# A change to a kernel

A Trainium2 kernel in raw Bass. Each change is traced through the code before it is run; then its result is given, and at the end why.

## The inputs

From the reference program:

~~~python
D_MODEL = 1024
BATCH = 1
SEQ = 1024
DEPTH = 1
HEAD_DIM = 64
ROPE_THETA = 10000.0
NORM_EPS = 1e-6
NEG_INF = -1e30
BIG = 1e4
NSA_HEADS = 8
NSA_KV_HEADS = 2
NSA_GROUP = NSA_HEADS // NSA_KV_HEADS
CMP_BLOCK = 32
CMP_STRIDE = 16
CMP_HIDDEN = 256
SLC_BLOCK = 64
SLC_TOPN = 8
SLC_LOCAL = 2
WINDOW = 512
NSA_QCHUNK = 64
DSA_HEADS = 8
IDX_HEADS = 4
IDX_DIM = 64
DSA_TOPK_MAX = 256
DSA_QCHUNK = 128
D_FF = -(-8 * D_MODEL // (3 * 256)) * 256
IN_SPLIT = (
    NSA_HEADS * HEAD_DIM,
    NSA_KV_HEADS * HEAD_DIM,
    NSA_KV_HEADS * HEAD_DIM,
    NSA_KV_HEADS * HEAD_DIM,
    NSA_KV_HEADS * HEAD_DIM,
    NSA_KV_HEADS * HEAD_DIM,
    NSA_KV_HEADS * HEAD_DIM,
    3 * NSA_HEADS,
    DSA_HEADS * HEAD_DIM,
    HEAD_DIM,
    HEAD_DIM,
    IDX_HEADS * IDX_DIM,
    IDX_DIM,
    IDX_HEADS,
    2 * D_MODEL,
)
D_IN = sum(IN_SPLIT)
kernel_name = 'hybrid_nsa_dsa_gated_block'
_drawn_inputs = setup_inputs
def setup_inputs(seed: int = 0) -> dict:
    key = jax.random.key(seed)
    ks = jax.random.split(key, 17)
    f32 = jnp.float32
    def w(k, shape, fan_in):
        return jax.random.normal(k, shape, f32) * fan_in ** -0.5
    def gain(k, shape):
        return 1.0 + 0.05 * jax.random.normal(k, shape, f32)
    return {
        'x': jax.random.normal(ks[0], (BATCH, SEQ, D_MODEL), f32),
        'norm_mix': gain(ks[1], (DEPTH, D_MODEL)),
        'w_in': w(ks[2], (DEPTH, D_MODEL, D_IN), D_MODEL),
        'cmp_pos_k': 0.1 * jax.random.normal(ks[3], (DEPTH, CMP_BLOCK, HEAD_DIM), f32),
        'cmp_w1_k': w(ks[4], (DEPTH, CMP_BLOCK * HEAD_DIM, CMP_HIDDEN), CMP_BLOCK * HEAD_DIM),
        'cmp_w2_k': w(ks[5], (DEPTH, CMP_HIDDEN, HEAD_DIM), CMP_HIDDEN),
        'cmp_pos_v': 0.1 * jax.random.normal(ks[6], (DEPTH, CMP_BLOCK, HEAD_DIM), f32),
        'cmp_w1_v': w(ks[7], (DEPTH, CMP_BLOCK * HEAD_DIM, CMP_HIDDEN), CMP_BLOCK * HEAD_DIM),
        'cmp_w2_v': w(ks[8], (DEPTH, CMP_HIDDEN, HEAD_DIM), CMP_HIDDEN),
        'w_branch_nsa': w(ks[9], (DEPTH, NSA_HEADS * HEAD_DIM, D_MODEL), NSA_HEADS * HEAD_DIM),
        'w_branch_dsa': w(ks[10], (DEPTH, DSA_HEADS * HEAD_DIM, D_MODEL), DSA_HEADS * HEAD_DIM),
        'w_out': w(ks[11], (DEPTH, D_MODEL, D_MODEL), D_MODEL),
        'norm_ffn': gain(ks[12], (DEPTH, D_MODEL)),
        'w_gate': w(ks[13], (DEPTH, D_MODEL, D_FF), D_MODEL),
        'w_up': w(ks[14], (DEPTH, D_MODEL, D_FF), D_MODEL),
        'w_down': w(ks[15], (DEPTH, D_FF, D_MODEL), D_FF),
        'norm_final': gain(ks[16], (D_MODEL,)),
    }
def setup_inputs(seed=0):
    import zlib
    import numpy as np
    out = dict(_drawn_inputs(seed))
    spreads = {}
    factors = {'norm_mix': 3.323, 'cmp_pos_k': 8.0, 'cmp_pos_v': 3.856, 'norm_ffn': 3.703}
    for name, (base, spread) in spreads.items():
        noise = np.random.default_rng([zlib.crc32(name.encode()), seed]).standard_normal(out[name].shape)
        drawn = base * np.exp(spread * noise) if base else spread * noise
        out[name] = __import__('jax').numpy.asarray(drawn.astype(out[name].dtype))
    for name, factor in factors.items():
        out[name] = (out[name] * factor).astype(out[name].dtype)
    return out
~~~

## The kernel

This version passes the check below. Parts that the changes do not touch are left out, as marked.

~~~python
from contextlib import ExitStack
import numpy as np
from concourse import mybir
F32 = mybir.dt.float32
F32R = mybir.dt.float32r
BF16 = mybir.dt.bfloat16
I32 = mybir.dt.int32
ALU = mybir.AluOpType
ACT = mybir.ActivationFunctionType
X = mybir.AxisListType.X
P = 128
HD = 64
NEG = -1e30
BIG = 1e4
EPS = 1e-6
def nth(keys):
    return {k: n + 1 for n, k in enumerate(keys)}
def hybrid_block(nc, A, out, scratch):
    _, S, D = A["x"].shape
    FF = A["w_gate"].shape[2]
    NT, KT, FT = S // P, D // P, FF // P
    HALF, HT = S // 2, S // 2 // P
    H, KV, G = 8, 2, 4
# ... lines 24 to 26 left out
    SLC, NSLC, TOPN = 64, S // 64, 8
    CSTR, CBLK = 16, 32
    NW = (S - CBLK) // CSTR + 1
# ... lines 30 to 32 left out
    (_, o_kc, _, _, _, o_kwn, _, _, o_qb, o_kb, _, _, _, _, o_gm) = off
# ... lines 34 to 44 left out
    def sem(name):
        return ctx.enter_context(nc.semaphore(name))
    def sb(stack, name, shape, dt=F32):
        return stack.enter_context(nc.sbuf_tensor(name, shape, dt))
    base, mix = ExitStack(), ExitStack()
# ... lines 50 to 53 left out
    v_b = sb(mix, "v_b", [P, NT, HD])
    TK = list(range(TOPK // P, NT))
# ... lines 56 to 65 left out
    v_slc = sb(mix, "v_slc", [P, NT, KV * HD])
# ... lines 67 to 72 stand in the diff
    bit_flip = sb(mix, "bit_flip", [P, 8], I32)
    bit_try = sb(mix, "bit_try", [P, 8], I32)
# ... lines 75 to 87 left out
    RAW, RING = 2, 4
    def ring_memory(stack, tag):
        raw = [sb(stack, f"{tag}_raw{n}", [P, 1024]) for n in range(RAW)]
        pairs = [[sb(stack, f"{tag}_{part}{n}", [P, 1024], F32R) for part in ("hi", "lo")] for n in range(RING)]
# ... lines 92 to 110 left out
    att = ExitStack()
    with ExitStack() as s:
        w2c = [sb(s, f"cmp_w2_{n}", [P, HH, 2, HD]) for n in "kv"]
        posc = [sb(s, f"cmp_pos_{n}", [P, CBLK]) for n in "kv"]
# ... lines 115 to 146 stand in the diff
    lower = sb(work, "lower_index", [P, NSLC, NSLC])
# ... lines 148 to 153 stand in the diff
    NF = FT // 2
    late = ExitStack()
# ... lines 156 to 179 left out
        ma = sb(s, "ma", [P, HALF])
        mb = sb(s, "mb", [P, HALF])
# ... lines 182 to 188 left out
        mTh = sb(s, "mTh", [P, KT, S], F32R)
        mTl = sb(s, "mTl", [P, KT, S], F32R)
        squares = sb(s, "squares", [P, D])
        mf = [sb(s, f"merged{n}", [P, HALF]) for n in range(2)]
        gl = [sb(s, f"gates{n}", [P, 2, HALF]) for n in range(2)]
# ... lines 194 to 206 left out
    psA = ctx.enter_context(nc.psum_tensor("psA", [P, 4, 512], F32))
    psT = ctx.enter_context(nc.psum_tensor("psT", [P, 4, 512], F32))
    psA2, psT2 = (ps[:].rearrange("p (a b) c -> p a (b c)", a=2) for ps in (psA, psT))
# ... lines 210 to 248 left out
    for n, (q, b, part) in enumerate(dadds):
# ... lines 250 to 254 left out
        mine = [a for a in dadds if a[0] == q]
# ... lines 256 to 260 left out
    TURN_T = {0: [(b, 0) for b in ("T1", "T3", "B22")], 1: [(b, 1) for b in ("T1", "T3", "B22")],
              2: [("T2", 0), ("T4", 0)], 3: [(b, 2) for b in ("T1", "T3", "B22")],
              4: [("T2", 1), ("T4", 1)] + [(b, 3) for b in ("T1", "T3", "B22")],
# ... lines 264 to 273 stand in the diff
            self.gone = []
# ... lines 275 to 306 left out
    w2 = Ring("w2", items2, free2, raw2, hi2, lo2)
# ... lines 308 to 320 left out
    units = [("dsa", i, h) for i in range(NT) for h in range(H)]
    ND = len(units)
# ... lines 323 to 337 stand in the diff
    def cmp_tile(u, stage):
# ... lines 339 to 341 left out
        return None
# ... lines 343 to 356 stand in the diff
            groups6.append(("ck", 0, 0))
# ... lines 358 to 374 stand in the diff
    sq_done, var_done, sd_done, xs_done = sem("sq"), sem("var"), sem("sd"), sem("xs")
# ... lines 376 to 383 left out
    g_stored = [sem(f"g_stored{n}") for n in range(2)]
    bs_done, rank_done = sem("blk_score_done"), sem("rank_done")
    dve_seq, pool_seq = sem("dve_seq"), sem("pool_seq")
    tk_done = sem("topk_bias")
    cw_in, pos_in, cx_k, cx_v = sem("cw_in"), sem("pos_in"), sem("cx_k"), sem("cx_v")
# ... lines 389 to 391 left out
    s_ps, s_done, p_done = sem("s_ps"), sem("s_done"), sem("p_done")
# ... lines 393 to 399 stand in the diff
    o_ps, h_done = sem("o_ps"), sem("h_done")
# ... lines 401 to 425 left out
    for n in range(len(items1)):
        if n < NCH:
            ch, a = n // 4, n % 4
# ... lines 429 to 435 stand in the diff
        frees += 3
# ... lines 437 to 452 left out
    def tok(i):
# ... lines 454 to 482 stand in the diff
    def _(sp):
# ... lines 484 to 547 left out
        for k in range(2, 2 * NT):
# ... lines 549 to 555 left out
            if k == CK_AT // 8 + 1:
                sp.wait_ge(t_dve, dve_took["ck", 0, 0])
                for a in ("win", "slc"):
# ... lines 559 to 576 stand in the diff
        load_gates(0)
# ... lines 578 to 583 stand in the diff
                w2.load(sp, n)
            if m >= 2:
                sp.wait_ge(m_done, m - 1)
# ... lines 587 to 701 left out
    def _(pool):
        total = [0]
        def made(ins):
            ins.then_inc(consts, 1)
            total[0] += 1
            pool.wait_ge(consts, total[0])
# ... lines 708 to 713 stand in the diff
        select(causal[:, S - P:S], ALU.is_ge, NEG, 0, 1, [[-1, P]])
        made(pool.memset(winb[:], 0.0))
# ... lines 716 to 719 left out
        def rope_cos(q):
# ... lines 721 to 728 left out
            for col, n in ROPED[c]:
                w = n * HD
                last = nc.gpsimd.tensor_tensor(heads(roped(q, col, w), n), heads(zs[q % 2][:, col:col + w], n),
# ... lines 732 to 741 left out
                w1.split_lo(pool, n)
# ... lines 743 to 764 stand in the diff
            seq[0] += 1
            pool.wait_ge(pool_seq, seq[0])
# ... lines 767 to 777 left out
        def block_bias(i):
            n, w = 2 * (i + 1), P * (i + 1)
            pool.wait_ge(rank_done, i - TOPN // 2 + 1)
            pool.wait_ge(s_done, ND + 16 * i)
# ... lines 782 to 784 left out
            then(last)
            for a in range(KV):
# ... lines 787 to 792 stand in the diff
                nc.gpsimd.tensor_tensor(c_s[:], c_s[:], c_st[:, 0, :].unsqueeze(2).to_broadcast([P, H, 64]), ALU.subtract)\
# ... lines 794 to 801 left out
                    block_scores(i)
# ... lines 803 to 816 stand in the diff
            w2.split_lo(pool, n)
# ... lines 818 to 842 left out
    def _(act):
        a_ = nc.scalar
# ... lines 845 to 955 left out
        for g in range(G_STEPS):
# ... lines 957 to 959 left out
# ... lines 960 to 965 stand in the diff
                ps = psT[:, g6["ch", 0, 0] % 2, :].rearrange("p (n a g w) -> p n a g w", n=2, a=HH, g=KV)
                a_.activation(hid_k[:].rearrange("p a (g w) -> p a g w", g=KV), ps[:, 0], ACT.Gelu_apprx_tanh)
                for r in range(2):
                    last = a_.activation(hid_v[:, :, :, r, :], ps[:, 1], ACT.Gelu_apprx_tanh)
                last.then_inc(t_act, 1)
            if u - 1 == CK_AT:
                act.wait_ge(t_ps, g6["ck", 0, 0] + 1)
# ... lines 973 to 978 stand in the diff
                act.wait_ge(t_ps, g6["cp", i, 0] + 1)
# ... lines 980 to 1018 stand in the diff
# ... lines 1019 to 1125 left out
    def _(pe):
        def three(ps, pairs, start=True, stop=True):
            for n, ((ah, al), (bh, bl)) in enumerate(pairs):
# ... lines 1129 to 1131 left out
                mm = pe.matmul(ps, al, bh, start=False, stop=last)
            return mm
        def turn4(bank, blocks):
# ... lines 1135 to 1141 stand in the diff
                kind, i, g = groups1[n - 4]
# ... lines 1143 to 1212 left out
        for g in range(G_STEPS):
# ... lines 1214 to 1222 left out
            three(psA[:, g % 4, :], [((hi[:, k, :], lo[:, k, :]), (xTh[:, k, half], xTl[:, k, half]))
                                     for k in range(KT)]).then_inc(g_ps, 1)
        pe.wait_ge(g_out, G_STEPS)
        pe.wait_ge(zt_out, len(turned))
        def group(key):
            n = g6[key]
            if n >= 2:
# ... lines 1230 to 1261 stand in the diff
                    pe.wait_ge(kT_in, 32)
                if u >= 2:
                    pe.wait_ge(s_done, u - 1)
                k0, n = keys_of(a, i)
                cols = slice(P * k0, P * (k0 + n))
                if a == "dsa":
                    if h == 0:
                        pe.wait_ge(q_in[i % 2], 16 * (i // 2 + 1))
                    mm = scores(psA2[:, u % 2, :], qt[i % 2][:, h, :], kbT[:, 0, cols], kbT[:, 1, cols], n)
                else:
                    if a == "win" and h == 0:
                        pe.wait_ge(q_in[i % 2], 16 * ((NT + i) // 2 + 1))
# ... lines 1274 to 1294 stand in the diff
                for n, done in ((0, cx_k), (1, cx_v)):
                    pe.wait_ge(done, 8)
# ... lines 1297 to 1325 left out
            if i is not None:
                pe.wait_ge(cp_done, i + 1)
                turn4(group(("cp", i, 0)), [c_p[:, 2 * n:2 * n + 2, :].rearrange("p a w -> p (a w)") for n in range(4)])\
                    .then_inc(t_ps, 1)
            i = cmp_tile(u, C_OUT)
            if i is not None:
                pe.wait_ge(t_act, act_took["cp", i, 0])
                bank = group(("co", i, 0))
# ... lines 1334 to 1347 stand in the diff
            for g in range(2):
# ... lines 1349 to 1453 left out
        last = 3
# ... lines 1455 to 1467 left out
    def _(dve):
        v_ = nc.vector
# ... lines 1470 to 1474 left out
        def then(ins):
            ins.then_inc(dve_seq, 1)
            seq[0] += 1
            dve.wait_ge(dve_seq, seq[0])
# ... lines 1479 to 1635 left out
        def block_compare(i):
            dve.wait_ge(bs_done, i - TOPN // 2 + 1)
            for a in range(KV):
# ... lines 1639 to 1641 left out
                last = v_.tensor_tensor(cmp_b[:, a], other, own, ALU.is_equal)
            return signal(last)
        def block_tied(i):
            dve.wait_ge(dve_seq, compared[i])
            for a in range(KV):
                last = v_.tensor_tensor(cmp_b[:, a], cmp_b[:, a], lower[:], ALU.mult)
# ... lines 1648 to 1655 left out
        def unit_scores(u):
# ... lines 1657 to 1660 left out
            elif a == "slc" and 2 * (i + 1) > TOPN:
                bias = slcb[:, h // G, 0:w]
                dve.wait_ge(sb_done, i - TOPN // 2 + 1)
            elif a == "dsa" and i in sc_at:
                bias = score_of(i)
# ... lines 1666 to 1674 stand in the diff
            dve.wait_ge(p_done, units.index((a, i, H - 1)) + 1)
            return signal(v_.reciprocal(psum_r[:, BR[a], i, :], psum_p[:, BR[a], i, :]))
        def row_gate(a, i):
# ... lines 1678 to 1698 stand in the diff
            if n > 2:
# ... lines 1700 to 1705 stand in the diff
                then(v_.memset(vbd[:], 0.0))
                dve.wait_ge(ck_hi, 1)
                bank = psT[:, g6["ck", 0, 0] % 2, :]
                v_.tensor_tensor(kcm[:, :, 1, :], bank[:, 0:P].rearrange("p (g w) -> p g w", g=KV),
                                 kcm[:, :, 0, :].bitcast(F32), ALU.subtract)
                for g in range(KV):
                    for r in range(2):
                        rows = slice(HD * r, HD * (r + 1))
                        last = v_.tensor_copy(vbd[rows, g, HD * r:HD * (r + 1)], bank[rows, P + HD * g:P + HD * (g + 1)])
                last.then_inc(t_dve, 1)
            if cmp_tile(u, C_BIAS) is not None:
# ... lines 1717 to 1730 stand in the diff
                cmp_max(cmp_tile(u, C_MAX))
# ... lines 1732 to 1739 left out
            if i is not None and i >= TOPN // 2:
                compared[i] = block_tied(i)
# ... lines 1742 to 1773 stand in the diff
            v_.tensor_scalar(hstat[:, r, 1, c], hstat[:, r, 0, c], 1.0 / D, EPS, ALU.mult, ALU.add).then_inc(hv_done, 1)
# ... lines 1775 to 1995 left out
    half = HD // 2
# ... lines 1997 to 2018 left out
~~~

## The check

Each version is built for the chip and then run in the instruction-level simulator with its race detector on. The run must end, and the outputs must be finite and agree with the reference within bounds. A version can fail by a data race, a semaphore race, a deadlock, NaN or inf, wrong values, a read of memory that it has not written, or a refusal by the build. The simulator fills memory that was never written with NaN and refuses most reads of bytes that still belong to an earlier tile.

## Change 1, to the kernel above

~~~diff
--- before.py
+++ after.py
@@ -67,6 +67,8 @@
     with ExitStack() as s:
         xsq = sb(s, "x_squares", [P, D])
     v_win = sb(mix, "v_win", [P, NT, KV * HD])
+    zero = sb(mix, "zero", [P, HD])
+    sb(mix, "skip_values", [P, 2496])
     nsa_gate = sb(mix, "nsa_gate", [P, NT, 3 * H])
     iw = sb(mix, "iw", [P, NT, IH])
     bit_cur = sb(mix, "bit_cur", [P, 8], I32)
@@ -115,32 +117,35 @@
         xc = [sb(s, f"cmp_x_{n}", [P, JP, KV, 64]) for n in "kv"]
         hid_k = sb(s, "cmp_hid_k", [P, HH, KV * 64])
         hid_v = sb(s, "cmp_hid_v", [P, HH, KV, 2, 64])
-    yTh, yTl = {}, {}
+    yTh, yTl, y_raw = {}, {}, {}
     for set_ in ("nsa", "dsa"):
-        yTh[set_] = sb(att, f"yTh_{set_}", [P, KT // 2, S], F32R)
-        yTl[set_] = sb(att, f"yTl_{set_}", [P, KT // 2, S], F32R)
+        yTh[set_, 0] = sb(att, f"yTh0_{set_}", [P, KT // 2, HALF], F32R)
+        yTl[set_, 0] = sb(att, f"yTl0_{set_}", [P, KT // 2, HALF], F32R)
+        with ExitStack() as s:
+            y_raw[set_] = sb(s, f"y_raw_{set_}", [P, KT // 2, HALF])
+        yTl[set_, 1] = sb(att, f"yTl1_{set_}", [P, KT // 2, HALF], F32R)
+    PT = 8
+    with ExitStack() as s:
+        pT = [sb(s, f"pT{n}", [P, 512]) for n in range(PT)]
+    for set_ in ("nsa", "dsa"):
+        yTh[set_, 1] = sb(att, f"yTh1_{set_}", [P, KT // 2, HALF], F32R)
     with ExitStack() as s:
         w1c = [sb(s, f"cmp_w1_{n}", [P, JP, HH * P]) for n in "kv"]
-    kT = {a: sb(att, f"kT_{a}", [P, KV, 2, S], F32R) for a in ("slc", "win")}
+    kT = {a: sb(att, f"kT_{a}", [P, KV, 2, S], F32R) for a in ("win", "slc")}
     work = ExitStack()
-    s_sb = [sb(work, f"s{n}", [P, S]) for n in range(2)]
+    SR = 6
+    s_sb = [sb(work, f"s{n}", [P, S]) for n in range(SR)]
     qt = [sb(work, f"q{n}", [P, H, P], F32R) for n in range(2)]
     kcm = sb(work, "k_cmp", [P, KV, 2, 64], F32R)
     vbd = sb(work, "v_cmp", [P, KV, P])
-    PR = 3
-    p_sb = [sb(work, f"p{n}", [P, S]) for n in range(PR)]
-    pT = [sb(work, f"pT{n}", [P, NT, P]) for n in range(2)]
+    cmp_b = sb(work, "cmp_equal", [P, KV, NSLC, NSLC])
     ya = [sb(work, f"ya{n}", [P, H * HD]) for n in range(2)]
-    yt = sb(work, "ytmp", [P, H * HD])
-    c_s = sb(work, "c_s", [P, H, 64])
-    c_p = sb(work, "c_p", [P, H, 64])
-    c_pT = sb(work, "c_pT", [P, 4, P])
+    acc = [sb(work, f"acc{n}", [P, G * P]) for n in range(2)]
+    yt = [sb(work, f"ytmp{n}", [P, G, 2, HD]) for n in range(2)]
     c_st = sb(work, "c_st", [P, 4, H])
     pg = sb(work, "p_group", [P, KV, 68])
     bs = sb(work, "blk_score", [P, KV, NSLC])
     rk = sb(work, "rank", [P, KV, NSLC])
-    cmp_a = sb(work, "cmp_above", [P, KV, NSLC, NSLC])
-    cmp_b = sb(work, "cmp_equal", [P, KV, NSLC, NSLC])
     free_blk = sb(work, "blk_free", [P, NT, NSLC])
     set_blk = sb(work, "blk_set", [P, NT, NSLC])
     seen = sb(work, "row_sees_window", [P, 1])
@@ -148,6 +153,11 @@
     nmax = sb(work, "nmax", [P, 3, NT, H])
     psum_p = sb(work, "psum_p", [P, 3, NT, H])
     psum_r = sb(work, "psum_r", [P, 3, NT, H])
+    sb(work, "skip_merged", [P, HALF + 2 * HALF])
+    c_s = sb(work, "c_s", [P, H, 64])
+    c_p = sb(work, "c_p", [P, H, 64])
+    c_pT = sb(work, "c_pT", [P, 4, P])
+    cmp_a = sb(work, "cmp_above", [P, KV, NSLC, NSLC])
     work.close()
     att.close()
     mix.close()
@@ -264,10 +274,13 @@
               5: [("T2", 2), ("T4", 2)], 6: [("T2", 3), ("T4", 3)]}
     tgroups = sum((TURN_T[h] for h in sorted(TURN_T)), [])
     tg = {k: n for n, k in enumerate(tgroups)}
+    MSEQ = [(j, 0) for j in range(3)] + [(j, 1) for j in range(3)]
+    MSEQ += [(j, half) for j in range(3, KT) for half in range(2)]
+    m_last = [MSEQ.index((j, 1)) for j in range(KT)]
     Z_STEPS, G_STEPS = 8 * len(ORDER), 4 * KT
     free1 = [8 * (n // 4) + 7 if n < NCH else Z_STEPS + 2 * (n - NCH) + 1 for n in range(len(items1))]
     M_STEPS, O_STEPS, F_STEPS = 2 * KT, 2 * NT, FT
-    free2 = [2 * j + 1 for j in range(KT)] + [M_STEPS + 8 * (n // 4) + 7 for n in range(8)]
+    free2 = m_last + [M_STEPS + 8 * (n // 4) + 7 for n in range(8)]
     class Ring:
         def __init__(self, tag, items, free, raw, hi, lo):
             self.items, self.free, self.raw, self.hi, self.lo = items, free, raw, hi, lo
@@ -323,15 +336,18 @@
     for i in range(NT):
         units += [("win", i, h) for h in range(H)] + [("slc", i, h) for h in range(H)]
     CH_AT, CK_AT = 36, 38
-    W2_AT = [ND + 64, ND + 72]
+    X_AT, MASKS_AT = [10, 17, 23, 28], 44
+    W2_AT = [ND + 64, ND + 72, len(units) + 2]
     BR = {"slc": 0, "win": 1, "dsa": 2}
     def keys_of(a, i):
         n = min(i + 1, WIN // P + 1) if a == "win" else i + 1
         return i + 1 - n, n
     def seg(n):
         return [(c, min(c + 512, n * P)) for c in range(0, n * P, 512)]
-    E_LAG, T_LAG, V_LAG, F_LAG, Y_LAG = 1, 2, 3, 4, 7
+    E_LAG, T_LAG, V_LAG = 1, 3, 1
+    O_LAG, F_LAG, Y_LAG = T_LAG + 1 + V_LAG + 1, T_LAG + 1 + V_LAG + 2, 8
     STEPS6 = len(units) + Y_LAG + 2
+    M_AT = [len(units) + T_LAG, len(units) + O_LAG, len(units) + Y_LAG + 1]
     C_BIAS, C_MAX, C_EXP, C_SUM, C_RECIP, C_TURN, C_RANK, C_OUT = 1, 2, 4, 5, 6, 8, 8, 9
     def at(u):
         return units[u] if 0 <= u < len(units) else (None, None, None)
@@ -343,14 +359,23 @@
     def y_of(u):
         a, i, h = at(u - Y_LAG)
         return (a, i) if a in ("slc", "dsa") and h == H - 1 else None
+    def group_of(u, lag):
+        a, i, h = at(u - lag)
+        return (a, i, h // G) if a and h % G == G - 1 else None
+    jobs, jobs_at = [], {u: [] for u in range(-1, STEPS6)}
+    last_job, pair_jobs = {}, {}
+    for u in range(1, len(units), 2):
+        a, i, h = units[u]
+        n = keys_of(a, i)[1]
+        mine = [(u, k, min(2, n - k)) for k in range(0, n, 2)]
+        first = (len(mine) + 1) // 2
+        for m, job in enumerate(mine):
+            jobs_at[u + T_LAG + (m >= first)].append(len(jobs))
+            jobs.append(job)
+        last_job[a, i, h // G] = pair_jobs[u - 1] = pair_jobs[u] = len(jobs) - 1
     groups6, opened = [], []
     for u in range(STEPS6):
-        a, i, h = at(u - T_LAG)
-        if a:
-            groups6 += [("p", u - T_LAG, g) for g in range(len(seg(keys_of(a, i)[1])))]
-        a, i, h = at(u - V_LAG)
-        if a and h == 0:
-            opened.append((a, i))
+        groups6 += [("p", j, 0) for j in jobs_at[u]]
         if u == CH_AT:
             groups6.append(("ch", 0, 0))
         if u == CK_AT:
@@ -358,17 +383,22 @@
         for key, stage in (("cs", 0), ("cp", C_TURN), ("co", C_OUT)):
             if cmp_tile(u, stage) is not None:
                 groups6.append((key, cmp_tile(u, stage), 0))
+        if group_of(u, O_LAG):
+            opened.append(group_of(u, O_LAG))
+            groups6.append(("o", *opened[-1]))
         if y_of(u):
             groups6.append(("y", *y_of(u)))
     g6 = {k: n for n, k in enumerate(groups6)}
     o6 = {k: n for n, k in enumerate(opened)}
     def by_act(key):
-        return key[0] in ("ch", "cp") or (key[0] == "p" and key[2] == 0)
+        return key[0] in ("ch", "cp") or (key[0] == "y" and key[2] >= HT) or (key[0] == "p" and key[1] % 2 == 0)
     act_took = nth([k for k in groups6 if by_act(k)])
     dve_took = nth([k for k in groups6 if not by_act(k)])
-    o_took = nth(opened)
     ysteps = nth([k for k in groups6 if k[0] == "y"])
     groups_y = list(ysteps)
+    y_halves = {h: nth([k for k in ysteps if (k[2] >= HT) == h]) for h in (False, True)}
+    chunks = [(set_, k) for set_ in ("dsa", "nsa") for k in range(KT // 2)]
+    CHUNK_AT = {"dsa": len(units) + O_LAG + 1, "nsa": len(units) + Y_LAG + 1}
     consts = sem("consts")
     x_in = [sem(f"x_in{n}") for n in range(XR)]
     table_in = sem("table_in")
@@ -393,7 +423,9 @@
     t_ps, t_act, t_dve = sem("t_ps"), sem("t_act"), sem("t_dve")
     cm_done, cs_out, ce_done = sem("cmp_max"), sem("cmp_less_max"), sem("cmp_exp")
     cr_done, cp_done, sb_done = sem("cmp_recip"), sem("cmp_probs"), sem("slc_bias_done")
-    pv_ps, o_out, y_done, yh_done = sem("pv_ps"), sem("o_out"), sem("y_added"), sem("yh")
+    pj_done, acc_out = sem("values_summed"), sem("acc_out")
+    y_done, yh_done = sem("y_added"), sem("yh")
+    yr_done, yc_hi, yc_lo = sem("y_raw_done"), sem("y_chunk_hi"), sem("y_chunk_lo")
     gl_in = [sem(f"gl_in{n}") for n in range(2)]
     m_ps, m_done, mh_done, ml_done = sem("m_ps"), sem("m_done"), sem("mh"), sem("ml")
     xl_in = [sem(f"xl_in{n}") for n in range(2)]
@@ -429,7 +461,7 @@
             w1.gone.append((w1.freed, 3 * ch + a + 1) if a < 3 else (z_ps, 8 * ch + 8))
         else:
             w1.gone.append((g_ps, 2 * (n - NCH) + 2))
-    w2.gone = [(m_ps, 2 * j + 2) for j in range(KT)]
+    w2.gone = [(m_ps, m + 1) for m in m_last]
     frees = 0
     for n in range(2):
         w2.gone += [(w2.freed, frees + 1), (w2.freed, frees + 2), (w2.freed, frees + 3), (o_ps, NT * (n + 1))]
@@ -454,29 +486,19 @@
         return slice(P * i, P * (i + 1))
     def heads(ap, n):
         return ap.rearrange("p (h d) -> p h d", h=n)
-    N_CONST1 = 9
+    N_CONST1 = 10
     N_CONST6 = N_CONST1 + 2 + 11
-    def windows(eng, n, done):
+    def windows(eng, n, u, done):
         for g in range(KV):
             src = kcvcT[HD * g:HD * (g + 1), n, :].rearrange("p (c s) -> p s c", s=CSTR)
-            for u in range(2):
-                for j in range(2):
-                    last = eng.tensor_tensor(
-                        xc[n][HD * u:HD * (u + 1), 8 * j:8 * j + 8, g, 0:NW], src[:, u::2, j:j + NW],
-                        posc[n][HD * g:HD * (g + 1), CSTR * j + u:CSTR * (j + 1):2].unsqueeze(2).to_broadcast([HD, 8, NW]),
-                        ALU.add)
-                    last.then_inc(done, 1)
-    def evac_p(eng, copy, v, act_side):
-        a, i, h = at(v)
-        for g, (c0, c1) in enumerate(seg(keys_of(a, i)[1])):
-            key = ("p", v, g)
-            if by_act(key) != act_side:
-                continue
-            eng.wait_ge(t_ps, g6[key] + 1)
-            if v >= 2:
-                eng.wait_ge(pv_ps, v - 1)
-            copy(pT[v % 2][:, c0 // P:c1 // P, :].rearrange("p k t -> p (k t)"), psT[:, g6[key] % 2, 0:c1 - c0])\
-                .then_inc(t_act if act_side else t_dve, 1)
+            for j in range(2):
+                eng.tensor_tensor(
+                    xc[n][HD * u:HD * (u + 1), 8 * j:8 * j + 8, g, 0:NW], src[:, u::2, j:j + NW],
+                    posc[n][HD * g:HD * (g + 1), CSTR * j + u:CSTR * (j + 1):2].unsqueeze(2).to_broadcast([HD, 8, NW]),
+                    ALU.add).then_inc(done, 1)
+    def of_job(j):
+        u, k, nk = jobs[j]
+        return units[u], k, nk, nk * 2 * P
     def roped(q, col, w):
         return (kcvc[q % 2] if zsteps[q][0] == CMP and col == 0 else ro[q % 2])[:, col:col + w]
     @block.sync
@@ -559,18 +581,18 @@
                     sp.dma_start(kT[a][:].rearrange("p a b s -> p (a b) s").bitcast(F32), kD[a]).then_inc(kT_in, 16)
             if k == NT + 3:
                 sp.wait_ge(s_done, ND)
-                sp.wait_ge(pv_ps, ND)
+                sp.wait_ge(pj_done, last_job["dsa", NT - 1, 1] + 1)
                 w2.load(sp, 0)
                 w2.load(sp, 1)
             if k == 2 * NT - 1:
                 w2.load(sp, 2)
                 w2.load(sp, 3)
-        sp.wait_ge(pv_ps, len(units))
-        sp.wait_ge(t_dve, len(dve_took))
+        sp.wait_ge(t_dve, dve_took["co", NT - 1, 0])
+        sp.wait_ge(bs_done, NT - TOPN // 2)
         for n in range(2):
             sp.wait_ge(g_stored[n], 16 * (G_STEPS // 2))
         def load_gates(m):
-            j, half = m // 2, m % 2
+            j, half = MSEQ[m]
             for b in range(2):
                 sp.dma_start(gl[m % 2][:, b, :], gD[KT * b + j, :, HALF * half:HALF * (half + 1)])\
                     .then_inc(gl_in[m % 2], 16)
@@ -578,6 +600,7 @@
         load_gates(1)
         for n in range(2 * RAW, RAW + RING):
             w2.load(sp, n)
+        sp.wait_ge(t_ps, len(groups6))
         sp.dma_start(gain2[:], A["norm_ffn"][0:1, :].to_broadcast([P, D])).then_inc(gain_in, 16)
         for m in range(M_STEPS):
             for n in w2.due(m - 2, RAW + RING):
@@ -708,6 +731,7 @@
         def select(ap, keep, fill, first, per_row, pattern):
             made(pool.affine_select(out=ap, in_=ap, compare_op=keep, fill=fill, base=first,
                                     pattern=pattern, channel_multiplier=per_row))
+        made(pool.memset(zero[:], 0.0))
         made(pool.memset(ident[:], 0.0))
         select(ident[:], ALU.not_equal, 1.0, 0, 1, [[-1, P]])
         made(pool.memset(causal[:], 0.0))
@@ -743,22 +767,21 @@
         pool.wait_ge(g_ps, G_STEPS)
         pool.wait_ge(pos_in, 16 * 4)
         pool.wait_ge(zt_out, len(turned))
-        for n, done in ((0, cx_k), (1, cx_v)):
+        for n in range(2):
             made(pool.memset(xc[n][:, :, :, NW:64], 0.0))
-            windows(nc.gpsimd, n, done)
-            pool.wait_ge(done, 8)
-        pool.wait_ge(tk_done, len(TK))
-        made(pool.memset(lower[:], 1.0))
-        select(lower[:], ALU.is_gt, 0.0, 0, 0, [[1, NSLC], [-1, NSLC]])
-        made(pool.memset(free_blk[:], 1.0))
-        select(free_blk[:], ALU.is_ge, 0.0, -2 * SLC, 1, [[P, NT], [-SLC, NSLC]])
-        made(pool.memset(free_blk[:, :, 0:1], 0.0))
-        made(pool.memset(set_blk[:], BIG))
-        select(set_blk[:], ALU.is_ge, NEG, 0, 1, [[P, NT], [-SLC, NSLC]])
-        select(set_blk[:, :, 1:NSLC], ALU.is_gt, 0.0, 3 * SLC, -1, [[-P, NT], [SLC, NSLC - 1]])
-        made(pool.memset(pg[:], 0.0))
-        made(pool.memset(seen[:], 1.0))
-        select(seen[:], ALU.is_ge, 0.0, 1 - CBLK, 1, [[0, 1]])
+        def block_masks():
+            pool.wait_ge(tk_done, len(TK))
+            made(pool.memset(lower[:], 1.0))
+            select(lower[:], ALU.is_gt, 0.0, 0, 0, [[1, NSLC], [-1, NSLC]])
+            made(pool.memset(free_blk[:], 1.0))
+            select(free_blk[:], ALU.is_ge, 0.0, -2 * SLC, 1, [[P, NT], [-SLC, NSLC]])
+            made(pool.memset(free_blk[:, :, 0:1], 0.0))
+            made(pool.memset(set_blk[:], BIG))
+            select(set_blk[:], ALU.is_ge, NEG, 0, 1, [[P, NT], [-SLC, NSLC]])
+            select(set_blk[:, :, 1:NSLC], ALU.is_gt, 0.0, 3 * SLC, -1, [[-P, NT], [SLC, NSLC - 1]])
+            made(pool.memset(pg[:], 0.0))
+            made(pool.memset(seen[:], 1.0))
+            select(seen[:], ALU.is_ge, 0.0, 1 - CBLK, 1, [[0, 1]])
         seq = [0]
         def then(ins):
             ins.then_inc(pool_seq, 1)
@@ -787,6 +810,14 @@
                 last = nc.gpsimd.tensor_tensor(slcb[:, a, w - P:w], slcb[:, a, w - P:w], causal[:, S - P:S], ALU.add)
             last.then_inc(sb_done, 1)
         for u in range(STEPS6):
+            if u in X_AT:
+                n, r = X_AT.index(u) // 2, X_AT.index(u) % 2
+                if any(group_of(v, F_LAG) for v in range(u)):
+                    pool.wait_ge(y_done, sum(1 for v in range(u) if group_of(v, F_LAG)))
+                windows(nc.gpsimd, n, r, (cx_k, cx_v)[n])
+                pool.wait_ge((cx_k, cx_v)[n], 4 * (r + 1))
+            if u == MASKS_AT:
+                block_masks()
             i = cmp_tile(u, C_MAX)
             if i is not None:
                 pool.wait_ge(cm_done, i + 1)
@@ -803,14 +834,22 @@
             i = cmp_tile(u, C_RANK)
             if i is not None and i >= TOPN // 2:
                 block_bias(i)
-            a, i, h = at(u - F_LAG)
-            if a in ("win", "slc") and h == H - 1:
-                y = ya[(ysteps["y", "slc", i] - 1) % 2]
-                pool.wait_ge(o_out, o_took[a, i])
-                if o_took[a, i] > NT + 1:
-                    pool.wait_ge(y_done, o_took[a, i] - NT - 1)
-                pool.wait_ge(t_dve, dve_took["co", i, 0])
-                nc.gpsimd.tensor_tensor(y[:], y[:], yt[:], ALU.add).then_inc(y_done, 1)
+            if group_of(u, F_LAG):
+                a, i, g = group_of(u, F_LAG)
+                o = o6[a, i, g]
+                n = ysteps["y", "dsa" if a == "dsa" else "slc", i]
+                y = heads(ya[(n - 1) % 2][:, G * HD * g:G * HD * (g + 1)], G)
+                part = [yt[o % 2][:, :, r, :] for r in range(2)]
+                pool.wait_ge(t_dve, dve_took["o", a, i, g])
+                if a == "dsa":
+                    if n > 2:
+                        pool.wait_ge(t_ps, g6[groups_y[n - 3]] + 1)
+                    nc.gpsimd.tensor_tensor(y, part[0], part[1], ALU.add).then_inc(y_done, 1)
+                else:
+                    pool.wait_ge(t_dve, dve_took["co", i, 0])
+                    pool.wait_ge(y_done, o)
+                    then(nc.gpsimd.tensor_tensor(part[0], part[0], part[1], ALU.add))
+                    nc.gpsimd.tensor_tensor(y, y, part[0], ALU.add).then_inc(y_done, 1)
             if u in W2_AT:
                 w2.split_lo(pool, W2_AT.index(u))
         for n in range(len(W2_AT), len(items2)):
@@ -960,6 +999,11 @@
             if g >= 2:
                 act.wait_ge(g_stored[g % 2], 16 * (g // 2))
             a_.activation(gst[g % 2][:], psA[:, g % 4, :], ACT.Sigmoid).then_inc(g_out, 1)
+        def chunks_hi(set_):
+            act.wait_ge(pj_done, len(jobs))
+            act.wait_ge(t_act, act_took["y", "dsa" if set_ == "dsa" else "slc", NT - 1])
+            for k in range(KT // 2):
+                a_.copy(yTh[set_, 1][:, k, :], y_raw[set_][:, k, :]).then_inc(yc_hi, 1)
         for u in range(STEPS6):
             if u - 1 == CH_AT:
                 act.wait_ge(t_ps, g6["ch", 0, 0] + 1)
@@ -973,6 +1017,8 @@
                 a_.copy(kcm[:, :, 0, :], psT[:, g6["ck", 0, 0] % 2, 0:P].rearrange("p (g w) -> p g w", g=KV))\
                     .then_inc(ck_hi, 1)
             if u in W2_AT:
+                if u >= len(units):
+                    act.wait_ge(s_done, len(units))
                 w2.split_hi(act, W2_AT.index(u))
             i = cmp_tile(u - 1, C_TURN)
             if i is not None:
@@ -980,39 +1026,58 @@
                 if i >= 1:
                     act.wait_ge(t_ps, g6["co", i - 1, 0] + 1)
                 a_.copy(c_pT[:].rearrange("p a t -> p (a t)"), psT[:, g6["cp", i, 0] % 2, :]).then_inc(t_act, 1)
+            if group_of(u, O_LAG):
+                key = group_of(u, O_LAG)
+                o = o6[key]
+                act.wait_ge(pj_done, last_job[key] + 1)
+                if o == 0:
+                    for n in range(2):
+                        act.wait_ge(g_stored[n], 16 * (G_STEPS // 2))
+                if o >= 2:
+                    act.wait_ge(t_ps, g6["o", *opened[o - 2]] + 1)
+                a_.copy(acc[o % 2][:], psT[:, 2 + o % 2, :]).then_inc(acc_out, 1)
             if y_of(u - 1):
                 key = ("y", *y_of(u - 1))
+                set_, i = key[1] if key[1] == "dsa" else "nsa", key[2]
+                ps = psT[:, g6[key] % 2, :].rearrange("p (k t) -> p k t", k=4)
                 act.wait_ge(t_ps, g6[key] + 1)
-                a_.copy(yTh["dsa" if key[1] == "dsa" else "nsa"][:, :, tok(key[2])],
-                        psT[:, g6[key] % 2, :].rearrange("p (k t) -> p k t", k=4)).then_inc(yh_done, 1)
+                if i < HT:
+                    a_.copy(yTh[set_, 0][:, :, tok(i)], ps).then_inc(yh_done, 1)
+                else:
+                    a_.copy(y_raw[set_][:, :, tok(i - HT)], ps).then_inc(t_act, 1)
+            for j in jobs_at[u]:
+                (a, i, h), k, nk, w = of_job(j)
+                if not by_act(("p", j, 0)):
+                    continue
+                act.wait_ge(t_ps, g6["p", j, 0] + 1)
+                if j >= PT:
+                    act.wait_ge(pj_done, j - PT + 1)
+                a_.copy(pT[j % PT][:, 0:w], psT[:, g6["p", j, 0] % 2, 0:w]).then_inc(t_act, 1)
             v = u - E_LAG
             a, i, h = at(v)
             if a:
                 n = P * keys_of(a, i)[1]
                 act.wait_ge(s_done, v + 1)
-                if v >= PR:
-                    b, j, _ = at(v - PR)
-                    act.wait_ge(t_ps, g6["p", v - PR, len(seg(keys_of(b, j)[1])) - 1] + 1)
-                a_.activation(p_sb[v % PR][:, 0:n], s_sb[v % 2][:, 0:n], ACT.Exp, scale=-1.0,
+                a_.activation(s_sb[v % SR][:, 0:n], s_sb[v % SR][:, 0:n], ACT.Exp, scale=-1.0,
                               bias=nmax[:, BR[a], i, h:h + 1],
                               accum_out=psum_p[:, BR[a], i, h:h + 1]).then_inc(p_done, 1)
-            v = u - T_LAG
-            if at(v)[0]:
-                evac_p(act, a_.copy, v, True)
+            for set_, first in CHUNK_AT.items():
+                if u == first:
+                    chunks_hi(set_)
             i = cmp_tile(u, C_EXP)
             if i is not None:
                 act.wait_ge(cs_out, i + 1)
                 if i > TOPN // 2:
                     act.wait_ge(bs_done, i - TOPN // 2)
                 a_.activation(c_p[:], c_s[:], ACT.Exp, scale=HD ** -0.5).then_inc(ce_done, 1)
-        act.wait_ge(pv_ps, len(units))
+        act.wait_ge(pj_done, len(jobs))
         for n in range(len(W2_AT), RING):
             w2.split_hi(act, n)
         for m in range(M_STEPS):
             for n in w2.due(m, RING):
                 w2.split_hi(act, n)
             act.wait_ge(m_done, m + 1)
-            j, half = m // 2, m % 2
+            j, half = MSEQ[m]
             a_.copy(mTh[:, j, HALF * half:HALF * (half + 1)], mf[m % 2][:]).then_inc(mh_done, 1)
         def squared(r, i, scratch):
             if r == 0 and i >= 1:
@@ -1135,7 +1200,7 @@
             for n, src in enumerate(blocks):
                 mm = pe.transpose(bank[:, P * n:P * (n + 1)], src, ident[:])
             return mm
-        pe.wait_ge(consts, 2)
+        pe.wait_ge(consts, 3)
         def turn_bank(key):
             n = g1[key]
             if n >= 4:
@@ -1230,32 +1295,35 @@
                 before = groups6[n - 2]
                 pe.wait_ge(*((t_act, act_took[before]) if by_act(before) else (t_dve, dve_took[before])))
             return psT[:, n % 2, :]
-        def accumulator(key):
-            n = o6[key]
-            if n >= 2:
-                pe.wait_ge(o_out, o_took[opened[n - 2]])
-            return psT[:, 2 + n % 2, :]
+        def accumulator(o, first):
+            if first and o >= 2:
+                pe.wait_ge(acc_out, o - 1)
+            return psT[:, 2 + o % 2, :]
         def m_step(m):
-            j, half = m // 2, slice(HALF * (m % 2), HALF * (m % 2 + 1))
+            j, half = MSEQ[m]
             pe.wait_ge(w2.lo_done, j + 1)
+            if half:
+                pe.wait_ge(yc_lo, len(chunks))
+            elif m == 0:
+                pe.wait_ge(t_dve, dve_took["y", "slc", HT - 1])
             if m >= 2:
                 pe.wait_ge(m_done, m - 1)
             hi, lo = w2.parts(j, KT)
             for b, set_ in enumerate(("nsa", "dsa")):
                 mm = three(psA[:, 2 * (m % 2) + b, :],
-                           [((hi[:, 4 * b + k, :], lo[:, 4 * b + k, :]), (yTh[set_][:, k, half], yTl[set_][:, k, half]))
+                           [((hi[:, 4 * b + k, :], lo[:, 4 * b + k, :]), (yTh[set_, half][:, k, :], yTl[set_, half][:, k, :]))
                             for k in range(4)])
             mm.then_inc(m_ps, 1)
         for u in range(STEPS6):
-            if u == len(units) + V_LAG:
+            for j in jobs_at[u]:
+                (a, i, h), k, nk, w = of_job(j)
+                uq = jobs[j][0]
+                pe.wait_ge(p_done, uq + 1)
+                turn4(group(("p", j, 0)), [s_sb[v % SR][:, P * c:P * (c + 1)] for c in range(k, k + nk) for v in (uq - 1, uq)])\
+                    .then_inc(t_ps, 1)
+            if u == M_AT[0]:
                 pe.wait_ge(s_done, len(units))
                 m_step(0)
-            v = u - T_LAG
-            a, i, h = at(v)
-            if a:
-                pe.wait_ge(p_done, v + 1)
-                for g, (c0, c1) in enumerate(seg(keys_of(a, i)[1])):
-                    turn4(group(("p", v, g)), [p_sb[v % PR][:, c:c + P] for c in range(c0, c1, P)]).then_inc(t_ps, 1)
             a, i, h = at(u)
             if a:
                 if u == ND:
@@ -1274,21 +1342,20 @@
                     kk = kT[a]
                     mm = scores(psA2[:, u % 2, :], qt[i % 2][:, h, :], kk[:, h // G, 0, cols], kk[:, h // G, 1, cols], n)
                 mm.then_inc(s_ps, 1)
-            v = u - V_LAG
-            a, i, h = at(v)
-            if a:
+            for j in jobs_at[u - V_LAG]:
+                (a, i, h), k, nk, w = of_job(j)
                 k0, n = keys_of(a, i)
-                for g in range(len(seg(n))):
-                    key = ("p", v, g)
-                    pe.wait_ge(*((t_act, act_took[key]) if by_act(key) else (t_dve, dve_took[key])))
-                bank = accumulator((a, i)) if h == 0 else psT[:, 2 + o6[a, i] % 2, :]
-                for k in range(n):
-                    if a == "dsa":
-                        val = v_b[:, k0 + k, :]
-                    else:
-                        val = (v_slc if a == "slc" else v_win)[:, k0 + k, HD * (h // G):HD * (h // G + 1)]
-                    mm = pe.matmul(bank[:, HD * h:HD * (h + 1)], pT[v % 2][:, k, :], val, start=(k == 0), stop=(k == n - 1))
-                mm.then_inc(pv_ps, 1)
+                pe.wait_ge(*((t_act, act_took["p", j, 0]) if by_act(("p", j, 0)) else (t_dve, dve_took["p", j, 0])))
+                c0 = 2 * P * (h % G // 2)
+                bank = accumulator(o6[a, i, h // G], k == 0 and c0 == 0)[:, c0:c0 + 2 * P]
+                for c in range(k, k + nk):
+                    val = v_b[:, k0 + c, :] if a == "dsa" else \
+                        (v_slc if a == "slc" else v_win)[:, k0 + c, HD * (h // G):HD * (h // G + 1)]
+                    rows, cols = slice(HD * (c % 2), HD * (c % 2 + 1)), slice(2 * P * (c - k), 2 * P * (c - k + 1))
+                    mm = pe.matmul(bank[rows], val, pT[j % PT][:, cols], start=(c < 2), stop=(c >= n - 2))
+                if n == 1:
+                    mm = pe.matmul(bank[HD:P], zero[:], pT[j % PT][:, 0:2 * P], start=True, stop=True)
+                mm.then_inc(pj_done, 1)
             if u == CH_AT:
                 pe.wait_ge(cw_in, 16 * 6)
                 bank = group(("ch", 0, 0))
@@ -1334,14 +1401,19 @@
                 for n in range(4):
                     mm = pe.matmul(bank[:, P * n:P * (n + 1)], c_pT[:, n, :], vbd[:, 2 * n // G, :], start=True, stop=True)
                 mm.then_inc(t_ps, 1)
+            if group_of(u, O_LAG):
+                o = o6[group_of(u, O_LAG)]
+                pe.wait_ge(acc_out, o + 1)
+                turn4(group(("o", *opened[o])), [acc[o % 2][:, P * k:P * (k + 1)] for k in range(G)]).then_inc(t_ps, 1)
+            if u == M_AT[1]:
+                m_step(1)
             if y_of(u):
                 a, i = y_of(u)
-                pe.wait_ge(*((y_done, 2 * i + 2) if a == "slc" else (o_out, o_took[a, i])))
+                pe.wait_ge(y_done, o6[a, i, 1] + 1)
                 y = ya[(ysteps["y", a, i] - 1) % 2]
                 turn4(group(("y", a, i)), [y[:, P * k:P * (k + 1)] for k in range(4)]).then_inc(t_ps, 1)
-        pe.wait_ge(t_dve, len(dve_took))
         pe.wait_ge(s_done, len(units))
-        for m in range(1, M_STEPS):
+        for m in range(2, M_STEPS):
             m_step(m)
         def turn_h(i):
             pe.wait_ge(hn_done, i + 1)
@@ -1666,9 +1738,9 @@
             else:
                 bias = causal[:, S - w:S]
             dve.wait_ge(s_ps, u + 1)
-            if u >= 2:
-                dve.wait_ge(p_done, u - 1)
-            v_.tensor_tensor_reduce(out=s_sb[u % 2][:, 0:w], in0=psA2[:, u % 2, 0:w], in1=bias, scale=-(HD ** -0.5),
+            if u >= SR:
+                dve.wait_ge(t_ps, g6["p", pair_jobs[u - SR], 0] + 1)
+            v_.tensor_tensor_reduce(out=s_sb[u % SR][:, 0:w], in0=psA2[:, u % 2, 0:w], in1=bias, scale=-(HD ** -0.5),
                                     scalar=3e38, op0=ALU.add, op1=ALU.min,
                                     accum_out=nmax[:, BR[a], i, h:h + 1]).then_inc(s_done, 1)
         def row_recip(a, i):
@@ -1678,21 +1750,16 @@
             branch, r = 1 if a == "slc" else 2, psum_r[:, BR[a], i, :]
             dve.wait_ge(dve_seq, rowed[a, i])
             return signal(v_.tensor_tensor(r, r, nsa_gate[:, i, H * branch:H * (branch + 1)], ALU.mult))
-        def scaled(a, i):
-            ps = heads(psT[:, 2 + o6[a, i] % 2, :], H)
-            r = psum_r[:, BR[a], i, :].unsqueeze(2).to_broadcast([P, H, HD])
+        def scaled(a, i, g):
+            o = o6[a, i, g]
+            key = ("o", a, i, g)
+            r = psum_r[:, BR[a], i, G * g:G * (g + 1)].unsqueeze(2).to_broadcast([P, G, 2 * HD])
             dve.wait_ge(dve_seq, rowed[a, i])
-            dve.wait_ge(pv_ps, units.index((a, i, H - 1)) + 1)
-            if a == "dsa":
-                n = ysteps["y", a, i]
-                if n > 2:
-                    dve.wait_ge(t_ps, g6[groups_y[n - 3]] + 1)
-                target = ya[(n - 1) % 2]
-            else:
-                if o_took[a, i] > NT + 1:
-                    dve.wait_ge(y_done, o_took[a, i] - NT - 1)
-                target = yt
-            v_.tensor_tensor(heads(target[:], H), ps, r, ALU.mult).then_inc(o_out, 1)
+            dve.wait_ge(t_ps, g6[key] + 1)
+            if o >= 2:
+                dve.wait_ge(y_done, o - 1)
+            v_.tensor_tensor(yt[o % 2][:].rearrange("p h r d -> p h (r d)"),
+                             psT[:, g6[key] % 2, :].rearrange("p (h c) -> p h c", h=G), r, ALU.mult).then_inc(t_dve, 1)
         def cmp_out(i):
             n = ysteps["y", "slc", i]
             dve.wait_ge(t_ps, g6["co", i, 0] + 1)
@@ -1700,6 +1767,29 @@
                 dve.wait_ge(t_ps, g6[groups_y[n - 3]] + 1)
             v_.tensor_tensor(heads(ya[(n - 1) % 2][:], H), heads(psT[:, g6["co", i, 0] % 2, :], H),
                              nsa_gate[:, i, 0:H].unsqueeze(2).to_broadcast([P, H, HD]), ALU.mult).then_inc(t_dve, 1)
+        def chunks_lo(set_):
+            for k in range(KT // 2):
+                dve.wait_ge(yc_hi, chunks.index((set_, k)) + 1)
+                v_.tensor_tensor(yTl[set_, 1][:, k, :], y_raw[set_][:, k, :], yTh[set_, 1][:, k, :].bitcast(F32), ALU.subtract)\
+                    .then_inc(yc_lo, 1)
+        def merged_lo(m):
+            j, half = MSEQ[m]
+            half = slice(HALF * half, HALF * (half + 1))
+            dve.wait_ge(mh_done, m + 1)
+            v_.tensor_tensor(mTl[:, j, half], mf[m % 2][:], mTh[:, j, half].bitcast(F32), ALU.subtract).then_inc(ml_done, 1)
+        def merged(m):
+            dve.wait_ge(m_ps, m + 1)
+            dve.wait_ge(gl_in[m % 2], 32 * (m // 2 + 1))
+            if m >= 1:
+                dve.wait_ge(m_done, m)
+            v_.tensor_tensor(ma[:], psA[:, 2 * (m % 2), :], gl[m % 2][:, 0, :], ALU.mult)
+            then(v_.tensor_tensor(mb[:], psA[:, 2 * (m % 2) + 1, :], gl[m % 2][:, 1, :], ALU.mult))
+            if m >= 2:
+                dve.wait_ge(mh_done, m - 1)
+                dve.wait_ge(ml_done, m - 1)
+            v_.tensor_tensor(mf[m % 2][:], ma[:], mb[:], ALU.add).then_inc(m_done, 1)
+            if m >= 1:
+                merged_lo(m - 1)
         rowed, c_summed, compared = {}, {}, {}
         for u in range(STEPS6):
             if u - 1 == CK_AT:
@@ -1717,14 +1807,22 @@
                 cmp_bias(cmp_tile(u, C_BIAS))
             if cmp_tile(u - 1, C_OUT) is not None:
                 cmp_out(cmp_tile(u - 1, C_OUT))
-            if y_of(u - 1):
+            if y_of(u - 1) and y_of(u - 1)[1] < HT:
                 a, i = y_of(u - 1)
                 key, set_ = ("y", a, i), "dsa" if a == "dsa" else "nsa"
-                dve.wait_ge(yh_done, ysteps[key])
-                v_.tensor_tensor(yTl[set_][:, :, tok(i)], psT[:, g6[key] % 2, :].rearrange("p (k t) -> p k t", k=4),
-                                 yTh[set_][:, :, tok(i)].bitcast(F32), ALU.subtract).then_inc(t_dve, 1)
-            if at(u - T_LAG)[0]:
-                evac_p(dve, v_.tensor_copy, u - T_LAG, False)
+                dve.wait_ge(yh_done, y_halves[False][key])
+                v_.tensor_tensor(yTl[set_, 0][:, :, tok(i)], psT[:, g6[key] % 2, :].rearrange("p (k t) -> p k t", k=4),
+                                 yTh[set_, 0][:, :, tok(i)].bitcast(F32), ALU.subtract).then_inc(t_dve, 1)
+            if group_of(u, F_LAG):
+                scaled(*group_of(u, F_LAG))
+            for j in jobs_at[u]:
+                (a, i, h), k, nk, w = of_job(j)
+                if by_act(("p", j, 0)):
+                    continue
+                dve.wait_ge(t_ps, g6["p", j, 0] + 1)
+                if j >= PT:
+                    dve.wait_ge(pj_done, j - PT + 1)
+                v_.tensor_copy(pT[j % PT][:, 0:w], psT[:, g6["p", j, 0] % 2, 0:w]).then_inc(t_dve, 1)
             if at(u)[0]:
                 unit_scores(u)
             if cmp_tile(u, C_MAX) is not None:
@@ -1742,32 +1840,18 @@
             i = cmp_tile(u - 2, C_RANK)
             if i is not None and i >= TOPN // 2:
                 block_ranked(i)
-            a, i, h = at(u - T_LAG)
+            a, i, h = at(u - 2)
             if a and h == H - 1:
                 rowed[a, i] = row_recip(a, i)
-            a, i, h = at(u - V_LAG)
-            if a in ("win", "slc") and h == H - 1:
-                rowed[a, i] = row_gate(a, i)
-            a, i, h = at(u - F_LAG)
-            if a and h == H - 1:
-                scaled(a, i)
-        def merged_lo(m):
-            j, half = m // 2, slice(HALF * (m % 2), HALF * (m % 2 + 1))
-            dve.wait_ge(mh_done, m + 1)
-            v_.tensor_tensor(mTl[:, j, half], mf[m % 2][:], mTh[:, j, half].bitcast(F32), ALU.subtract).then_inc(ml_done, 1)
-        for m in range(M_STEPS):
-            dve.wait_ge(m_ps, m + 1)
-            dve.wait_ge(gl_in[m % 2], 32 * (m // 2 + 1))
-            if m >= 1:
-                dve.wait_ge(m_done, m)
-            v_.tensor_tensor(ma[:], psA[:, 2 * (m % 2), :], gl[m % 2][:, 0, :], ALU.mult)
-            then(v_.tensor_tensor(mb[:], psA[:, 2 * (m % 2) + 1, :], gl[m % 2][:, 1, :], ALU.mult))
-            if m >= 2:
-                dve.wait_ge(mh_done, m - 1)
-                dve.wait_ge(ml_done, m - 1)
-            v_.tensor_tensor(mf[m % 2][:], ma[:], mb[:], ALU.add).then_inc(m_done, 1)
-            if m >= 1:
-                merged_lo(m - 1)
+                if a != "dsa":
+                    rowed[a, i] = row_gate(a, i)
+            if u == M_AT[0] + 1:
+                merged(0)
+            for set_, first in CHUNK_AT.items():
+                if u == first:
+                    chunks_lo(set_)
+        for m in range(1, M_STEPS):
+            merged(m)
         merged_lo(M_STEPS - 1)
         def rooted(r, c, n, squares_done):
             dve.wait_ge(hq_done, squares_done)
~~~

### Trace

1. Hunks in order.
- Mix gains `zero` and `skip_values`.
- In att, `yTh`/`yTl` split by half. `y_raw` shares bytes with `yTl[.,1]`, eight `pT` share bytes with `yTh[.,1]`, and `kT` is reordered.
- In work there are six `s_sb`, no `p_sb`, and `acc` and `yt` doubled; `skip_merged` is added and `c_s..cmp_a` move to the end.
- `MSEQ`, `m_last`, `free2` and `w2.gone` change.
- Lags, `jobs`, `groups6`, `act_took`, `dve_took` and the semaphores `pj_done`, `acc_out`, `yc_hi`, `yc_lo` are new or changed.
- `windows` gets a row half. `N_CONST1` becomes 10.
- SP gates load earlier.
- Pool takes `X_AT`, `MASKS_AT` and the group adds.
- ACT takes `acc`, the job copies, in-place exp and `chunks_hi`.
- PE takes jobs, the transposed value matmul, "o" groups and early `m_step`.
- DVE takes `scaled` per group, `chunks_lo` and early `merged(0)`.

2. Space. Old att is 65536 + 32768 = 98304 bytes. New att is 2*24576 + 16384 + 32768 = 98304. Work grows 8192 and mix grows 256 + 9984, so growth is about 18 KiB. The base, mix and late totals are in left-out lines, so no total can be formed.

3. Does the compression phase still fit under dead bytes? `w2c` 2048, `posc` 256, `xc` 16384 and `hid` 3072 make 21760 bytes, under the nsa part of 24576. First nsa y write: slc 0 h=7 is unit 79, y at step 87, long after CH at 36 and CK at 38. `w1c` (32768) lies under both `kT`, whose load waits for `dve_took["ck", 0, 0]`. No clash.

4. Constants. `zero` is the first `made`, so ident is complete at 3 and PE waits `consts, 3`. The masks are 2+3+3+1+2 = 11, and the two xc memsets match `N_CONST6 = N_CONST1 + 2 + 11`. Where `N_CONST6` is waited for is left out; masks now come at pool step 44. The DVE loop's printed opening has no such wait.

5. `windows`: each call makes KV*2 = 4 increments. Calls r=0,1 give 4 and 8, and PE waits for 8. X_AT steps 10, 17, 23, 28 precede CH_AT 36. The y_done wait at step 17 asks for groups with F step 10 and 14, so 2, already issued by pool. It can be met.

6. Jobs. Unit 1 (dsa, i=0): n=1, mine = [(1,0,1)], turned at step 4, values at step 5. For i=7, n=8: four jobs, two at u+3 and two at u+4, values at u+4 and u+5. PE waits `p_done, uq+1`, which ACT meets at step uq+1. `jobs_at` has key -1 for u=0, and the last value step is 191+5 = 196, below STEPS6 = 202.

7. Can `s_sb` be overwritten early? DVE at u=6 waits for the turn of `pair_jobs[0]`, at PE step 4. For even u generally uq = u-5 and the last turn is at step u-1, ahead of scores u. The in-place exp is between s_done and p_done. The turn's completion is the wait, so the reuse is ordered and no cycle forms.

8. `pT`: job j waits `pj_done, j-7`, covering job j-8. Parity gives each slot one writing engine. Held.

9. Value matmul. `val` is [128,64] and pT columns [128,256], so output is [64,256] at partitions 0 or 64, within one 2 KiB bank and legal starts. Blocks are ordered c outer, head inner, so columns 256*(c-k) match. Do start flags wipe another sum? The Trainium skill's PSUM page says first_mm clears the bank on the quadrants written. Even and odd c use different quadrants. Pair 1 (columns 256 on) starts at PE step two units later, after pair 0's last value job (u+5 against u+6), so nothing cleared is still accumulating. n=3: starts at c=0,1, stops at c=1,2, one per half. n=1: the odd half gets a product with `zero`, so it is written.

10. Accumulator banks 2 and 3. Group o waits `acc_out, o-1`, group o-2 copied. ACT copies after `last_job[key] + 1`. `acc` reuse waits the "o" turn of o-2. ACT reads one bank while PE writes the other, so no bank conflict.

11. Turning `acc`: each 128-column block gives columns (r d). `yt` is [P,4,2,64] and `scaled` multiplies [P,4,128]. `rowed` for unit h=7 is set at its step +2, i.e. 9 for i=0, and first `scaled` is step 10. It is defined in time, and `p_done` for h=7 is waited for.

12. `yt` reuse: DVE waits `y_done, o-1`, pool group o-2 finished. Pool waits `dve_took["o", ...]`. For win and slc it also waits `co` and `y_done, o`, so adds into `ya` are ordered. dsa overwrites `ya` only after the y turn two back (`groups_y[n - 3]`). PE's y turn waits `o6[a, i, 1] + 1`, at step +8 against pool +7.

13. Counts. DVE order per step: ck, cs, co, y (u-1), o (u-1), then p (u). groups6 has o before y, a possible mismatch. "o" steps are 9, 13, … (1 mod 4) and y steps 15, 23, … (3 mod 4), so they never share a step. ACT order cp, y, p agrees with `act_took`. `y_halves[False]` runs 1..8 as `yh_done` does.

14. Deadlock through pool: `block_bias` at stage 8 waits for `rank_done` from DVE stage 10. DVE meets at most one `scaled` in those steps, needing only groups through o-2. No cycle, given `cmp_tile` placement, whose lines are left out.

15. Group waits on PE: "o" at step u waits `acc_out, o+1` from ACT step u, which needs value jobs of step u-1 at the latest. A p group after "o" or y needs evacuation by DVE or ACT at step u, and both come before those engines' p copies.

16. Halves. `chunks_hi` waits all `pj_done` before touching `yTh[.,1]`, so `pT` is dead, and waits its own last y copy: nsa at 201, y copy at 200. `chunks_lo` waits `yc_hi` per chunk in order dsa then nsa, and subtracts in place on identical addresses. `m_step` with half 1 waits `yc_lo, 8`; half 0 waits the DVE y of slc 3, which follows every earlier low half.

17. Early merge. `m_step(0)` at 195 waits s_done 192 and uses psA banks 0 and 1. `m_step(1)` at 198 uses banks 2 and 3 while DVE reads 0 and 1. Item 0 and 1 splits are at 128 and 136. `m_last` = 3,4,5,7,9…; `w2.gone` follows m_ps m+1. Item 4 reuses slot 0 at m=3 and is needed at m=8. Gates follow MSEQ everywhere: load, merged, mTh and mTl.

18. Early gate loads. SP waits only for the last `co`, `bs_done` 4 and g_stored. `cmp_out` precedes `block_ranked` in one DVE step, so if `gl` reached `cmp_a` there would be a race. The sizes before `gl` are left out. `skip_merged` (6144) plus `c_s`, `c_p`, `c_pT` is 12288, exactly mf and gl together, which would leave `cmp_a` outside. This cannot be settled on the printed lines. The moved `qt` and `s_sb` over phase-1 bytes are likewise unseen.

19. Weighing: every printed count, bank and slot closes. The riskiest new access is `yTh[set_, 1]` over `pT`, closed by `act.wait_ge(pj_done, len(jobs))`. What remains is the hidden layout under `gl`, `mf` and `ma`, where a data race would be the likeliest failure. The forecast is a pass.

Verdict before the run: it passes the check (chance of passing: 72 in 100).

### Result

The version failed with a data race.

~~~text
RaceCondition: Single-core race (core 0)
READ(cmp_above) without proper synchronization with prior op WRITE(gates1) that updates gl_in1 to 32, but this READ only waited on gl_in1 >= 0. The prior op is SDMA packets on HWDGE queue of SP (qSPDynamicHW) engines 0,1,2,3,4,5,6,7,8,9,10,11,12,13,14,15 (#150 on engine 0).
Prior Instruction I-331 :  SP DMACopy out=[dt.float32@gates1_set+512:[[1024, 128], [1, 512]]] in=[dt.float32@scratch_gates_set+1179648:[[1024, 128], [1, 512]]] queue=qSPDynamicHW mode=Copy oob_is_err=True cce_op=AluOpType.bypass single_packet=False ant_dge_precooked=True  update:S[gl_in1]+=16
Current Instruction I-17676 : DVE TensorReduce wait:S[slc_bias_done]>=3 out=[dt.float32@rank_set:[[32, 128], [1, 32]]] in=[dt.float32@cmp_above_set:[[512, 128], [16, 32], [1, 16]]] op=AluOpType.add axis=AxisListType.X  update:S[dve_seq]++1
~~~

## Trying a fix

Step 18 found it: I-331 fills `gates1`, whose bytes reach `cmp_above`, while I-17676 still reduces it into `rank`. SP waits only for the last `co` and `bs_done` 4. It must also await `rank_done` 4, the signal Pool already uses for the finished rank.

~~~diff
--- before.py
+++ after.py
@@ -590,4 +590,5 @@
         sp.wait_ge(t_dve, dve_took["co", NT - 1, 0])
         sp.wait_ge(bs_done, NT - TOPN // 2)
+        sp.wait_ge(rank_done, NT - TOPN // 2)
         for n in range(2):
             sp.wait_ge(g_stored[n], 16 * (G_STEPS // 2))
~~~

`block_bias(7)` already waits for `rank_done` 4, so the count is reached, and likely after the reduction of `cmp_above`. SP issues both gate loads behind that wait. Ranking tile 7 needs `slc_bias_done` 3 and no later SP load, so no cycle is seen, and no byte is added. The remaining risk is a second race in the layout under `mf`, `ma` or the ring, which the first one could have hidden. Chance of passing: 77 in 100.

The patched version passed the check.

The run confirms the added order; the patched version was not run on a chip. The patch cures the fault and keeps the narrowed waits; both gate loads now stand behind the last ranking. "SP waits only for" is false: two `g_stored` waits, which do not cover the ranking, also stand before the loads. Nor "must" it be `rank_done`: any signal raised once the reduce has finished, and that needs no later SP load, would serve. That `rank_done` follows the reduce rests on left-out lines, as "likely" concedes.

## Why change 1 failed

A DMA that writes reused bytes has to be ordered after the last access to them, here a read; the rule comes from the message and the code. Before the change, `sp.wait_ge(t_dve, len(dve_took))` counted late DVE evacuations, behind the ranking in DVE's order. `bs_done` precedes even the comparison. On a chip the DMA could overwrite the comparisons and spoil ranks (not run).

The trace in hindsight. Step 18 saw the missing order, offered a sum that "would leave `cmp_a` outside", and called the layout unsettled. Step 19 named a data race there the likeliest failure and still forecast a pass. That sum started `mf` at `skip_merged`, which no line shows. The pad is `HALF + 2 * HALF`, 6144 bytes, while the two `mf` take 4096, so the sizes do not call for that start. Another alignment fits: `c_s`, `c_p`, `c_pT` and `cmp_a` are 2048 bytes each, 8192 together, exactly the two `gl`. The last 2048 bytes, `cmp_a`, would then fall on the second half of gates1, as the message bears out.

The exact base is not printed. The moved buffers, the pad's name and the narrowed waits together pointed to this overlap, and each of the four buffers needed its last reader checked against those waits. Step 19 named `yTh[set_, 1]` over `pT` as the riskiest new access, but the access that failed was `gl` over `cmp_a`.

To carry over. When a full-drain wait before a DMA into reused memory is narrowed to a few counts, list every buffer placed under the target and check that its last access has finished before one of the counts that the issuing engine still waits for, also within one engine's step.
